# A change to a kernel

A Trainium2 kernel in Tile. Each change is traced through the code before it is run; then its result is given, and at the end why.

## The inputs

From the reference program:

~~~python
D_MODEL = 1024
BATCH = 1
SEQ = 1024
DEPTH = 1
D_MIX = D_MODEL
SB_HEAD_DIM = 64
SB_WIDTH = D_MIX // 2
SB_HEADS = SB_WIDTH // SB_HEAD_DIM
GDN_HEAD_DIM = 128
GDN_WIDTH = D_MIX - SB_WIDTH
GDN_HEADS = GDN_WIDTH // GDN_HEAD_DIM
CONV_WIDTH = 4
CHUNK = 64
BLOCK_Q = 128
EPS = 1e-6
IN_SPLITS = (SB_WIDTH, SB_WIDTH, SB_WIDTH, SB_WIDTH,
             GDN_WIDTH, GDN_WIDTH, GDN_WIDTH, GDN_WIDTH,
             GDN_HEADS, GDN_HEADS)
D_IN = sum(IN_SPLITS)
kernel_name = "hybrid_stickbreak_gated_deltanet_block"
_drawn_inputs = setup_inputs
def setup_inputs(seed: int = 0) -> dict:
    key = jax.random.key(seed)
    ks = jax.random.split(key, 10)
    f32 = jnp.float32
    x = jax.random.normal(ks[0], (BATCH, SEQ, D_MODEL), f32)
    norm1_w = 1.0 + 0.02 * jax.random.normal(ks[1], (DEPTH, D_MODEL), f32)
    w_in = jax.random.normal(ks[2], (DEPTH, D_MODEL, D_IN), f32) * D_MODEL ** -0.5
    sb_norm_w = 1.0 + 0.02 * jax.random.normal(ks[3], (DEPTH, SB_HEAD_DIM), f32)
    gdn_conv_w = jax.random.normal(ks[4], (DEPTH, CONV_WIDTH, 3 * GDN_WIDTH), f32) * CONV_WIDTH ** -0.5
    gdn_A_log = jnp.log(jax.random.uniform(ks[5], (DEPTH, GDN_HEADS), f32, 1.0, 16.0))
    dt = jnp.exp(jax.random.uniform(ks[6], (DEPTH, GDN_HEADS), f32, float(np.log(1e-3)), float(np.log(1e-1))))
    gdn_dt_bias = dt + jnp.log(-jnp.expm1(-dt))
    gdn_norm_w = 1.0 + 0.02 * jax.random.normal(ks[7], (DEPTH, GDN_HEAD_DIM), f32)
    w_out = jax.random.normal(ks[8], (DEPTH, D_MIX, D_MODEL), f32) * D_MIX ** -0.5
    final_norm_w = 1.0 + 0.02 * jax.random.normal(ks[9], (D_MODEL,), f32)
    return {"x": x, "norm1_w": norm1_w, "w_in": w_in, "sb_norm_w": sb_norm_w,
            "gdn_conv_w": gdn_conv_w, "gdn_A_log": gdn_A_log, "gdn_dt_bias": gdn_dt_bias,
            "gdn_norm_w": gdn_norm_w, "w_out": w_out, "final_norm_w": final_norm_w}
def setup_inputs(seed=0):
    import zlib
    import numpy as np
    out = dict(_drawn_inputs(seed))
    spreads = {}
    factors = {'norm1_w': 3.154, 'sb_norm_w': 6.45, 'gdn_norm_w': 7.69, 'final_norm_w': 2.846}
    for name, (base, spread) in spreads.items():
        noise = np.random.default_rng([zlib.crc32(name.encode()), seed]).standard_normal(out[name].shape)
        drawn = base * np.exp(spread * noise) if base else spread * noise
        out[name] = __import__('jax').numpy.asarray(drawn.astype(out[name].dtype))
    for name, factor in factors.items():
        out[name] = (out[name] * factor).astype(out[name].dtype)
    return out
~~~

## The kernel

This version passes the check below. Parts that the changes do not touch are left out, as marked.

~~~python
import heapq
from contextlib import ExitStack
import numpy as np
import concourse.bass as bass
import concourse.tile as tile
from concourse import mybir
from concourse.masks import make_identity
F32 = mybir.dt.float32
F32R = mybir.dt.float32r
I32 = mybir.dt.int32
AF = mybir.ActivationFunctionType
ALU = mybir.AluOpType
AX = mybir.AxisListType
P = 128
T = 1024
D = 1024
NB = T // P
NK = D // P
SBH = 8
SBD = 64
GH = 4
# ... lines 22 to 28 stand in the diff
def _rsqrt(V, pool, y, a, n, tag):
    u = pool.tile([P, n], F32, tag=tag, name=tag) if pool else tag
    V.tensor_scalar(y.bitcast(I32), a.bitcast(I32), -0.5, float(0x5F3759DF), ALU.mult, ALU.add)
    for _ in range(3):
        V.scalar_tensor_tensor(u, y, -0.5, y, ALU.mult, ALU.mult)
        V.tensor_tensor(u, u, a, ALU.mult)
        r = V.scalar_tensor_tensor(y, u, 1.5, y, ALU.add, ALU.mult)
    return r
def _rsqrt1(V, y, a, h, u):
    V.tensor_scalar(y.bitcast(I32), a.bitcast(I32), -0.5, float(0x5F3759DF), ALU.mult, ALU.add)
    V.tensor_scalar(h, a, -0.5, None, ALU.mult)
    for _ in range(3):
        V.scalar_tensor_tensor(u, y, h, y, ALU.mult, ALU.mult)
        V.scalar_tensor_tensor(y, u, 1.5, y, ALU.add, ALU.mult)
class Op:
    def __init__(self, eng, ins, cost, prio, seq, table):
        self.eng, self.ins, self.cost, self.prio, self.seq, self.table = eng, ins, cost, prio, seq, table
        self.waits, self.ready, self.end, self.users, self.followers, self.begun = 0, 0.0, None, [], [], False
        self.port, self.urgent = False, False
class Region:
    def __init__(self, shape, space, before):
        self.free = int(np.prod(shape[1:]))
        self.space = space
        n = 1 if space == bass.MemoryType.PSUM else 4 * self.free if space == "SB" else -(-self.free * shape[0] // 16)
        self.writer = np.full(n, -1, np.int64)
        self.mark = np.zeros(n, bool)
        self.reads, self.ops, self.before, self.prev, self.held = [], [], before, None, False
# ... lines 56 to 74 left out
    def __init__(self, ck, pool, space="SB", before=()):
        self.ck, self.pool, self.space, self.before = ck, pool, space, list(before)
        self.slots, self.all, self.last = {}, [], {}
# ... lines 78 to 83 left out
        slots = self.slots.setdefault(key, [])
        before = list(self.before)
# ... lines 86 to 91 left out
        self.last[key] = r
        slots.append(r)
        self.all.append(r)
        self.ck.regions[t.tensor.name] = r
        return t
    def room(self, tag, bufs):
        slots = self.slots.get(tag, ())
        return len(slots) < bufs or any(r.idle(self.ck.now) for r in slots)
    def ops(self):
        return [o for r in self.all for o in r.ops]
class Model:
    def __init__(self, engines):
        self.now, self.events, self.seq = 0.0, [], 0
        self.regions = {}
        self.heads = {e: [] for e in "VAGS"}
        self.busy = {e: False for e in "VAGS"}
        self.order = {e: [] for e in "VAGS"}
        self.pe, self.pe_busy, self.pe_began, self.table, self.dma = [], False, 0.0, None, 0.0
        self.prio, self.pe_rows = 0, 128
        self.held = {"V": 0.0, "G": 0.0}
        self.soon, self.eager, self.urgent = {e: {} for e in "VAGS"}, True, False
        for e, real in engines.items():
            setattr(self, e, Recorder(self, e, real))
# ... lines 115 to 117 left out
    def hold(self, held, *tiles):
        for t in tiles:
            self.regions[t.tensor.name].held = held
# ... lines 121 to 124 left out
    def record(self, eng, ins, outs, inputs, cost, table):
# ... lines 126 to 181 left out
        elif not op.waits:
# ... lines 183 to 196 left out
        u.ready = max(u.ready, t)
# ... lines 198 to 202 left out
    def finish(self, op):
        op.end = self.now
        for u in op.users:
            self.wake(u, op.end + self.hop(op, u))
        self.at(op.end + HOPS.get(op.eng + "P", 320), lambda: None)
# ... lines 208 to 212 left out
    def start(self, eng):
# ... lines 214 to 228 left out
        if op.port:
            wait = max(0.0, self.held["G" if eng == "V" else "V"] - self.now)
# ... lines 231 to 260 left out
    def __init__(self, model, eng, real):
        self.model, self.eng, self.real = model, eng, real
# ... lines 263 to 279 left out
    if eng == "V" and name in ("tensor_scalar", "tensor_copy") and outs[0].space != bass.MemoryType.PSUM and outs[0].shape[-1] % 2 == 0:
# ... lines 281 to 289 left out
def cost(eng, name, args, kw):
# ... lines 291 to 313 left out
        return 127 + 0.912 * n
    if name == "tensor_reduce":
        n = size(args[1])
# ... lines 317 to 322 stand in the diff
        self.waits, self.gate = [], None
    def ready(self, ck):
        if self.gate and not self.gate():
            return False
        return all(o.end is not None and o.end + HOPS.get(o.eng + "P", 320) <= ck.now for o in self.waits)
def interleave(ck, room, streams):
    while streams:
        now = []
        if not ck.pe:
            free = room()
# ... lines 333 to 340 left out
        ck.prio = s.other
# ... lines 342 to 354 left out
def block(tc, xT_d, x_d, n1_d, wE_d, wC_d, conv_d, alog_d, dtb_d, mixw_d, wo_d, fnw_d, out_d):
    nc = tc.nc
    ck = Model({"V": nc.vector, "A": nc.scalar, "G": nc.gpsimd, "P": nc.tensor, "S": nc.sync})
    V, A, G, TE, S = ck.V, ck.A, ck.G, ck.P, ck.S
    with ExitStack() as top:
        top.enter_context(tc.manual_schedule(engines={mybir.EngineType.PE}))
        def open_pool(name, space="SB", ctx=top, before=(), **kw):
            if space != "SB":
                kw["space"] = getattr(bass.MemoryType, space)
            return Pool(ck, ctx.enter_context(tc.tile_pool(name=name, bufs=1, **kw)), space, before)
        cst = open_pool("cst")
        dr = open_pool("dr", bass.MemoryType.DRAM)
        ps = open_pool("ps", bass.MemoryType.PSUM)
        def pst(tag, bufs):
            return ps.tile([P, 512], F32, tag=tag, bufs=bufs, name=tag)
        pp = lambda: pst("pp", 2)
        pc = lambda: pst("pc", 1)
        pz = lambda: pst("pz", 4)
        po = lambda: pst("po", 1)
        step = cst.tile([P, 512], F32, name="step")
        ident = step[:, 384:512]
        sel = cst.tile([P, P], F32, name="sel")
        conv = sel[:, 2:50].rearrange("p (a b) -> p a b", b=4)
        n1, mixw, rstd, rs8, ns8, al2 = [sel[:, 50 + 8 * i:58 + 8 * i] for i in range(6)]
        alog, dtb = al2[:, 0:GH], al2[:, GH:]
        rbc = cst.tile([P, T], F32, name="rbc")
# ... lines 381 to 385 left out
        rsg = cst.tile([P, GH, NB], F32, name="rsg")
# ... lines 387 to 392 left out
        v_s = dr.tile([NB, P, SBH, 2, SBD], F32R, name="v_s")
        gate_s = dr.tile([NK, P, T], F32, name="gate_s")
        o_s = dr.tile([4, P, T], F32, name="o_s")
        ss_s = dr.tile([4, 4, 2, 256], F32, name="ss_s")
        rs_s = dr.tile([4, 4, 2, 256], F32, name="rs_s")
        og_s = dr.tile([NB, P, GH, P], F32, name="og_s")
        cum_s = dr.tile([2, GH, NB, P], F32, name="cum_s")
        dt_s = dr.tile([GH, 2, P, 4, P], F32, name="dt_s")
        xd0 = dr.tile([32, 32], F32, name="xd0")
# ... lines 402 to 410 stand in the diff
        class Columns:
            def __init__(self, e):
                self.e, self.raw, self.hl = e, [], []
            def load(self):
                ck.prio, prio = WEIGHTS, ck.prio
                for u in range(2):
                    r = pr.tile([P, 512], F32, tag="wer", bufs=2, name="wer")
# ... lines 418 to 420 left out
            def split(self):
                ck.prio, prio = WEIGHTS, ck.prio
                r = self.raw[len(self.hl)]
                h = pr.tile([P, 4, P], F32R, tag="weh", bufs=3, name="weh")
                l = pr.tile([P, 4, P], F32R, tag="wel", bufs=3, name="wel")
                hf = h.rearrange("p k e -> p (k e)")
                A.activation(hf, r, AF.Copy)
                G.tensor_tensor(l.rearrange("p k e -> p (k e)"), r, hf.bitcast(F32), ALU.subtract)
                self.hl.append((h, l))
                ck.prio = prio
        def mm3(out, lh, ll, rh, rl, start, stop):
            TE.matmul(out, lh, rh, start=start, stop=False)
            TE.matmul(out, lh, rl, start=False, stop=False)
            TE.matmul(out, ll, rh, start=False, stop=stop)
        sm = at_.tile([P, 384], F32, tag="sg2", name="sm")
        ones, triu = [at_.tile([P, P * n], F32, tag=f"sg{n - 1}", name="one")[:, 0:P] for n in (1, 2)]
        ga = sm[:, 0:64].rearrange("p (b e) -> p b e", e=8)
# ... lines 438 to 441 left out
        G.affine_select(triu, ones, pattern=[[1, P]], compare_op=ALU.is_ge, fill=0.0, base=0, channel_multiplier=-1)
        def sums(tags):
            n = 3 - len(tags)
            t = [at_.tile([P, n, 512], F32R, tag=tag, bufs=bufs, name="xt") for tag, bufs in tags]
            return t[0][:, 0, :], t[-1][:, n - 1, :]
        rows = [("kh", 1), ("kl", 1), ("q2", 1), ("v2a", 2), ("v2a", 2), ("cc", 2), ("cc", 2), ("sg7", 1)]
        xt = {"2": [sums(t) for t in [[("ah", 2), ("al", 2)], [("ah", 2), ("al", 2)], [("sg6", 1), ("sg5", 1)], [("sg4", 1), ("sg3", 1)]]]}
        lower, upper = slice(0, 512), slice(512, T)
# ... lines 450 to 456 left out
            w = (pr if last else s0).tile([P, 264], F32, **(dict(tag="wel", bufs=3) if last else dict(tag="w", bufs=7)), name="w")
# ... lines 458 to 462 left out
        raw, cols0 = {}, {}
        korder = (0, 4, 1, 5, 2, 6, 3, 7)
        for k in korder:
# ... lines 466 to 473 left out
            if k > 3:
                A.activation(r[:, upper], r[:, upper], AF.Copy, scale=n1k)
                A.activation(xh[:, k, lower], r[:, lower], AF.Copy, scale=n1k)
# ... lines 477 to 483 stand in the diff
                bs = slice(b * P, (b + 1) * P)
                mm3(qp[b][:, 0:264], xh[:, k, bs], xl[:, k, bs], cols0[k][:, 0, :], cols0[k][:, 1, :], k == 0, k == 7)
        S.dma_start(alog, alog_d.partition_broadcast(P))
        S.dma_start(dtb, dtb_d.partition_broadcast(P))
        for b in range(6, NB):
            bs = slice(b * P, (b + 1) * P)
            for k in korder:
                mm3(qp[b][:, 0:264], xh[:, k, bs], xl[:, k, bs], cols0[k][:, 0, :], cols0[k][:, 1, :], k == 0, k == 7)
        for b in range(NB):
            tag, bufs = rows[b]
            xr = at_.tile([P, T], F32, tag=tag, bufs=bufs, name="xr")
# ... lines 495 to 500 left out
        ck.prio = RSTD
        V.tensor_scalar(ssx, ssx, 1.0 / D, EPS, ALU.mult, ALU.add)
        _rsqrt(V, None, rstd, ssx, NB, ux)
        ck.prio = 0
# ... lines 505 to 539 left out
            dg = at_.tile([P, 2, P], F32, tag="oe", bufs=2, name="dg")
# ... lines 541 to 551 left out
                pt = pr.tile([P, 264], F32, tag="weh", bufs=3, name="vr")
# ... lines 553 to 555 left out
        ck.eager = False
# ... lines 557 to 573 left out
        gd = open_pool("gd", ctx=gdn_ctx, before=s0.ops())
        gi, xinv = [], []
        def inverse_tiles():
            s1_ctx.close()
            gi.append(open_pool("gi", ctx=gdn_ctx, before=s1.ops(), side="right"))
# ... lines 579 to 583 left out
        flags = {"v0": True}
        gst = {}
# ... lines 586 to 623 left out
            cs = at_.tile([P, 2 * P], F32, tag="oe", bufs=2, name="cs")
# ... lines 625 to 644 left out
                lo = pr.tile([P, 512], F32R, tag="kt", bufs=2, name="kt")
                kt = lo.bitcast(F32)
                first(V.tensor_tensor, kt, pt, rbc[:, hs], ALU.mult)
                hi = pr.tile([P, 512], F32R, tag="sqh", bufs=1, name="sqh")
# ... lines 649 to 653 left out
        def q_evac(i):
            def evac(pt, half):
                hs = slice(half * 512, (half + 1) * 512)
                hi = pr.tile([P, 512], F32R, tag="sqh", bufs=1, name="sqh")
                lo = pr.tile([P, 512], F32R, tag="kt", bufs=2, name="kt")
                first(A.activation, hi, pt, AF.Copy)
                first(V.tensor_tensor, lo, pt, hi.bitcast(F32), ALU.subtract)
                S.dma_start(qk_s[i, 0, :, hs].bitcast(F32), hi.bitcast(F32))
                return S.dma_start(qk_s[i, 1, :, hs].bitcast(F32), lo.bitcast(F32))
            return evac
        gate7 = []
        def z_evac(i):
# ... lines 666 to 671 stand in the diff
                A.activation(zs, zt, AF.Sigmoid)
                r = G.tensor_tensor(zt, zt, zs, ALU.mult)
                if i == NK - 1:
                    gate7.append(zt)
                    return r
                return S.dma_start(gate_s[n, :, hs], zt)
# ... lines 678 to 714 left out
            def __init__(self, names):
                self.names = names
                self.evacs, self.hl, self.a, self.s = [], [], [], None
# ... lines 718 to 733 left out
            def sums(self):
                if self.s is None:
                    ck.prio, prio = BANK, ck.prio
                    a11, a12, a21, a22 = self.a
                    s1, s2 = self.s = [gd.tile([P, 512], F32, tag="at", bufs=2, turn=True, name="ws") for _ in range(2)]
                    ck.hold(True, s1, s2)
                    V.tensor_tensor(s1, a21, a22, ALU.add)
                    V.tensor_tensor(s2, a11, s1, ALU.subtract)
                    V.tensor_tensor(a21, a21, a11, ALU.subtract)
                    self.src = [a11, s2, a12, a21, a22, s1, s2]
                    ck.prio = prio
# ... lines 745 to 751 left out
                h = pr.tile([P, 4, P], F32R, tag="weh", bufs=3, name="weh")
                l = pr.tile([P, 4, P], F32R, tag="wel", bufs=3, name="wel")
# ... lines 754 to 787 left out
            def split(nxt, n):
                while nxt and len(nxt[1].hl) < n:
                    nxt[1].split()
# ... lines 791 to 898 left out
        def until(name):
            yield lambda: name in flags
            yield flags[name]
# ... lines 902 to 1010 left out
            at = gd.tile([P, 4, P], F32, tag="at", bufs=2, turn=True, name="at")
# ... lines 1012 to 1040 left out
            br = gi[0].tile([P, 32, 32], F32, tag="br", name="br")
# ... lines 1042 to 1061 left out
            wc = gi[0].tile([P, 8, 32], F32, tag="wc", name="wc")
# ... lines 1063 to 1115 left out
        def gdn_chain(h, g):
# ... lines 1117 to 1122 left out
            for j in range(4):
# ... lines 1124 to 1140 left out
                if c < NB - 1:
# ... lines 1142 to 1146 left out
                    else:
                        t_s = V.scalar_tensor_tensor(s_new, s_prev, gsc["egl"][:, h, c:c + 1], ds, ALU.mult, ALU.add)
                    yield None if pend else t_s
                if pend:
                    yield pend.pop()()
                def out(c=c, j=j, s_in=s_prev, vr=vr):
                    ob = pz()[:, 0:P]
# ... lines 1154 to 1160 stand in the diff
                    return t_s
                pend.append(out)
                if c < NB - 1:
# ... lines 1164 to 1166 left out
            gst[h]["state"] = s_prev
        hd = {}
        ccs = []
        def attention():
            yield lambda: "dec" in flags and "sums" in flags
            for i in range(2):
                ccs.append(at_.tile([P, T + 1], F32, tag="cc", bufs=2, name="cc"))
# ... lines 1174 to 1176 left out
                kh = at_.tile([P, T], F32R, tag="kh", name="kh")
                kl = at_.tile([P, T], F32R, tag="kl", name="kl")
                q2 = at_.tile([P, T], F32R, tag="q2", name="q2")
                v2 = at_.tile([P, NB, P], F32R, tag="v2a", bufs=2, name="v2a")
# ... lines 1181 to 1241 left out
                    ah = at_.tile([P, 512], F32R, tag="ah", bufs=2, name="ah")
                    al = at_.tile([P, 512], F32R, tag="al", bufs=2, name="al")
# ... lines 1244 to 1258 left out
                    oe = at_.tile([P, 2 * P], F32, tag="oe", bufs=2, turn=True, name="oe")
# ... lines 1260 to 1285 left out
        def factors():
            for heads, sums, quarters in ((slice(0, 3), "23", range(4)), (3, "32", range(3)), (3, "33", range(3, 4))):
# ... lines 1288 to 1290 left out
                pieces = lambda d: (d[heads, quarters[0]:quarters[-1] + 1].rearrange("p h t -> (p h t)") if heads == 3
                                    else d[heads].rearrange("j p h t -> (j p h t)")).rearrange("(q f) -> q f", f=m)
                yield S.dma_start(ss, pieces(ss_s))
                ck.urgent = True
                _rsqrt(V, None, rs, ss, m, us)
                ck.urgent = False
                r = S.dma_start(pieces(rs_s), rs)
                for j in range(3) if sums == "23" else [3]:
# ... lines 1299 to 1463 stand in the diff
                tc.add_manual_dep(b.ins, a.ins.name, order, reason="order")
def kernel(x, norm1_w, w_in, sb_norm_w, gdn_conv_w, gdn_A_log, gdn_dt_bias, gdn_norm_w, w_out, final_norm_w):
    import numpy as np
    import concourse.bacc as bacc
    from concourse.bass_utils import run_bass_kernel_spmd
    arrays = layout(x, norm1_w, w_in, sb_norm_w, gdn_conv_w, gdn_A_log, gdn_dt_bias, gdn_norm_w, w_out, final_norm_w)
    nc = bacc.Bacc("TRN2", target_bir_lowering=False, num_devices=1, dynamic_dma_scratch_size=1024)
    args = [nc.dram_tensor(n, a.shape, mybir.dt.from_np(a.dtype), kind="ExternalInput").ap() for n, a in arrays.items()]
    args.append(nc.dram_tensor("out", (T, D), F32, kind="ExternalOutput").ap())
# ... lines 1473 to 1486 left out
    mixw = np.stack([np.concatenate([sbw, sbw])] * 4 + [np.asarray(gdn_norm_w)[0]] * 4, axis=1)
# ... lines 1488 to 1490 left out
~~~

## The check

Each version is built for the chip and then run in the instruction-level simulator with its race detector on. The run must end, and the outputs must be finite and agree with the reference within bounds. A version can fail by a data race, a semaphore race, a deadlock, NaN or inf, wrong values, a read of memory that it has not written, or a refusal by the build. The simulator fills memory that was never written with NaN and refuses most reads of bytes that still belong to an earlier tile. Tile gives a tile its slot at its first write; tiles of one tag take their slots in the order in which the code first writes them, while other ready work may be reordered; a deadlock over slots is found when the kernel is built.

## Change 1, to the kernel above

~~~diff
--- before.py
+++ after.py
@@ -22,7 +22,7 @@
 EPS = 1e-6
 ORDER = "a0+a1 G01+G00 a2+a3 k0+k1 G02 G1 k2 G2 k3 G3 z0 z1 z2 z3 z4 z5 z6 z7".split()
 WINDOWS = 6
-OUT_WEIGHTS, DELTA, WEIGHTS, COMBINED, LATE, BANK, SPLIT, RSTD, WINDOW, OUTPUT, RESULT, DECAYS = -1, 0, 2, 3, 0.5, 5, 4, -0.5, 10, 12, 20, 25
+OUT_WEIGHTS, DELTA, WEIGHTS, COMBINED, LATE, BANK, SPLIT, RSTD, WINDOW, OUTPUT, RESULT, DECAYS, SUMS, SCALES, PIECES = -1, 0, 2, 3, 0.5, 5, 4, -0.5, 10, 12, 20, 25, 22, 21, 11
 HOPS = {"AV": 124, "AG": 145, "AA": 130, "VV": 124, "VA": 150, "VG": 200, "GV": 118, "GA": 150, "GG": 125, "PA": 156, "PV": 127,
         "PG": 156, "AP": 320, "VP": 320, "GP": 320, "SP": 970, "PS": 156}
 PORT = 60
@@ -317,6 +317,13 @@
     if name == "tensor_tensor_scan":
         return 60 + 2.09 * n
     return (130 if name in ("scalar_tensor_tensor", "tensor_scalar") and isinstance(args[2], bass.AP) else 69) + 1.04 * n
+class Halves:
+    def __init__(self, tiles):
+        self.tiles = tiles
+    def __getitem__(self, at):
+        p, k, cols = at
+        n = cols.start // 512
+        return self.tiles[n][p, k, cols.start - 512 * n:cols.stop - 512 * n]
 class Stream:
     def __init__(self, gen, prio, other):
         self.gen, self.prio, self.other = gen, prio, other
@@ -402,9 +409,10 @@
         at_ = open_pool("att", side="right")
         proj_ctx = top.enter_context(ExitStack())
         pr = open_pool("pr", side="right")
-        px = open_pool("px", ctx=proj_ctx, side="right")
-        xh = px.tile([P, NK, T], F32R, name="xh")
-        xl = px.tile([P, NK, T], F32R, name="xl")
+        pxu = open_pool("pxu", ctx=proj_ctx, side="right")
+        low_ctx = top.enter_context(ExitStack())
+        pxl = open_pool("pxl", ctx=low_ctx, side="right")
+        xh, xl = [Halves([p.tile([P, NK, 512], F32R, name=f"x{n}") for p in (pxl, pxu)]) for n in "hl"]
         s0_ctx, s1_ctx = [top.enter_context(ExitStack()) for _ in range(2)]
         s0 = open_pool("s0", ctx=s0_ctx)
         s1 = open_pool("s1", ctx=s1_ctx, side="right")
@@ -477,7 +485,7 @@
                 A.activation(xh[:, k, upper], r[:, upper], AF.Copy)
                 V.scalar_tensor_tensor(xl[:, k, lower], r[:, lower], n1k, xh[:, k, lower].bitcast(F32), ALU.mult, ALU.subtract)
                 V.tensor_tensor(xl[:, k, upper], r[:, upper], xh[:, k, upper].bitcast(F32), ALU.subtract)
-            for hs in () if k > 3 else (slice(0, T),) if k else (slice(0, 256), slice(256, 512), upper):
+            for hs in () if k > 3 else (lower, upper) if k else (slice(0, 256), slice(256, 512), upper):
                 A.activation(xh[:, k, hs], r[:, hs], AF.Copy, scale=n1k)
                 V.scalar_tensor_tensor(xl[:, k, hs], r[:, hs], n1k, xh[:, k, hs].bitcast(F32), ALU.mult, ALU.subtract)
             for b in range(6):
@@ -666,6 +674,8 @@
             n = (i + 4) % NK
             def evac(pt, half):
                 hs = slice(half * 512, (half + 1) * 512)
+                if i == NK - 1:
+                    ck.prio = LATE - 0.1
                 zt = pr.tile([P, 512], F32, tag="kt", bufs=2, name="zt")
                 first(V.tensor_tensor, zt, pt, rbc[:, hs], ALU.mult)
                 zs = pr.tile([P, 512], F32, tag="sqh", bufs=1, name="zs")
@@ -1154,7 +1164,12 @@
                     if c > 0:
                         TE.matmul(ob, kq[:, j, 1, :], s_in, start=True, stop=False)
                     TE.matmul(ob, at[:, j, :], vr, start=(c == 0), stop=True)
-                    oe = gi[0].tile([P, P], F32, tag="goe", name="goe")
+                    if h < GH - 1:
+                        oe = gi[0].tile([P, P], F32, tag="goe", name="goe")
+                    else:
+                        if c == 0:
+                            gst["oe"] = gi[0].tile([P, NB, P], F32, tag="br", name="goe")
+                        oe = gst["oe"][:, c, :]
                     A.activation(oe, ob, AF.Copy)
                     S.dma_start(og_s[c, :, h, :], oe)
                     A.activation(ob, ob, AF.Square, accum_out=ssg[:, h, c:c + 1])
@@ -1299,165 +1314,358 @@
                     for p in quarters:
                         flags[f"c{j}{2 * p}."] = flags[f"c{j}{2 * p + 1}."] = r
                 yield
-        wts = {}
+        ready, done, slots, xres, xraw = {}, set(), [], {}, {}
+        wmat, wready = {}, {}
+        f32 = lambda ap: ap.bitcast(F32)
         pools = {}
-        def wo_raw(k):
-            pool, tag, bufs = {4: (pools[0], "wor", 1), 5: (pools[0], "xr", 1), 6: (pools[0], "mh", 1), 7: (pools[0], "ml", 1),
-                               0: (at_, "v2a", 2), 1: (at_, "kh", 1), 2: (at_, "sg7", 1), 3: (at_, "v2a", 2)}[k]
-            r = pool.tile([P, D], F32, tag=tag, bufs=bufs, name="wor")
-            wts[k] = r
-            return S.dma_start(r, wo_d[k * P:(k + 1) * P, :])
-        def wo_split(k):
-            w, pool = wts[k], pools[k < 4]
-            wh, wl = [pool.tile([P, D], F32R, name=f"wo{n}{k}") for n in "hl"]
-            A.activation(wh, w, AF.Copy, scale=mixw[:, k:k + 1])
-            wts[k] = (wh, wl, V.scalar_tensor_tensor(wl, w, mixw[:, k:k + 1], wh.bitcast(F32), ALU.mult, ALU.subtract))
+        last_window, last_pair = f"s{SBH - 1}{NB - 1}", f"e{SBH - 1}{NB // 2 - 1}"
+        two = lambda ap: ap.rearrange("p (c n) -> p c n", c=2)
+        def quadrant(name, hi, lo, part=None):
+            for k in range(4) if part is None else part:
+                wmat[name, k] = (hi[:, k, :], lo[:, k, :])
         def out_weights():
             yield lambda: "g" in flags
             gdn_ctx.close()
-            pools[0] = open_pool("f0", before=gd.ops() + gi[0].ops())
-            flags["pool0"] = True
-            raws = [wo_raw(k) for k in range(4, NK)]
-            for k in range(4, NK):
-                yield raws[k - 4]
-                wo_split(k)
+            f0 = pools[0] = open_pool("f0", before=gd.ops() + gi[0].ops())
+            raws, todo = [], []
+            LOWS = {"T1": V, "T2": V, "T3": V, "T4": V}
+            wdh, wdl = [f0.tile([P, 4, D], F32R, name=f"wd{n}") for n in "hl"]
+            def row(k, pool=f0, tag="raw", bufs=6):
+                w = pool.tile([P, D], F32, tag=tag, bufs=bufs, name="wor")
+                ck.hold(True, w)
+                ck.prio = OUT_WEIGHTS
+                S.dma_start(w, wo_d[k * P:(k + 1) * P, :])
+                ck.prio = SCALES
+                r = A.activation(w, w, AF.Copy, scale=mixw[:, k:k + 1])
+                ck.prio = OUT_WEIGHTS
+                return w, r
+            def half(w):
+                return w[:, lower], w[:, upper]
+            def split_row(w, h, l, prio):
+                ck.prio = prio
+                A.activation(h, w, AF.Copy)
+                return V.tensor_tensor(l, w, h.bitcast(F32), ALU.subtract)
+            for k in range(4):
+                w = f0.tile([P, D], F32, tag="raw", bufs=6, turn=True, name="wor")
+                raws.append((w, S.dma_start(w, wo_d[(4 + k) * P:(5 + k) * P, :])))
+            for k, (w, r) in enumerate(raws):
+                yield r
+                sc = mixw[:, 4 + k:5 + k]
+                A.activation(wdh[:, k], w, AF.Copy, scale=sc)
+                wready["11", k] = wready["12", k] = V.scalar_tensor_tensor(wdl[:, k], w, sc, f32(wdh)[:, k], ALU.mult, ALU.subtract)
             flags["wo"] = True
-            yield lambda: f"s{SBH - 1}{NB - 1}" in flags
-            for k in (0, 1):
-                wo_raw(k)
+            for n, hs in ((1, lower), (2, upper)):
+                quadrant(f"1{n}", wdh[:, :, hs], wdl[:, :, hs])
+            wa = [row(k)[0] for k in (2, 3, 0, 1)]
+            yield lambda: last_window in flags
+            def pieces(k, tags):
+                h, l = [at_.tile([P, D], F32R, tag=tag, bufs=bufs, name="wa") for tag, bufs in tags]
+                w = wa[(2, 3, 0, 1).index(k)]
+                ck.prio = PIECES
+                A.activation(h, w, AF.Copy)
+                r = V.tensor_tensor(l, w, f32(h), ALU.subtract)
+                for n, hs in ((1, lower), (2, upper)):
+                    wmat[f"2{n}", k], wready[f"2{n}", k] = (h[:, hs], l[:, hs]), r
+                if k > 1:
+                    ck.hold(False, w)
+            def sums(w, u):
+                ck.prio = SUMS
+                (b11, b12), (b21, b22) = half(w), half(u)
+                for d, a, b, op in ((b11, b12, b11, ALU.subtract), (b12, b12, b22, ALU.subtract), (b22, b11, b22, ALU.subtract), (b21, b21, b22, ALU.add)):
+                    V.tensor_tensor(d, a, b, op)
+                return {"T2": b22, "T1": b11, "T3": b12, "T4": b21}
+            pieces(2, (("kh", 1), ("kl", 1)))
+            pieces(3, (("cc", 2), ("cc", 2)))
+            yield lambda: last_pair in flags
+            pieces(0, (("q2", 1), ("sg7", 1)))
+            pieces(1, (("v2a", 2), ("v2a", 2)))
+            for tags in (((at_, "ah", 2), (at_, "al", 2)),) * 2 + (((at_, "sg3", 1), (at_, "sg4", 1)), ((at_, "sg5", 1), (at_, "sg6", 1))):
+                slots.append([pool.tile([P, 512], F32R, tag=tag, bufs=bufs, name="mo") for pool, tag, bufs in tags])
             flags["late"] = True
-            yield lambda: f"e{SBH - 1}{NB // 2 - 1}" in flags
-            for k in (2, 3):
-                wo_raw(k)
+            wd = []
+            for k in range(2):
+                yield lambda: f0.room("raw", 6)
+                wd.append((row(4 + k)[0], wa[2 + k]))
+                t = sums(*wd[k])
+                todo.append((k, t))
+            flags["w0"] = True
+            def split_sums(k, t, *names):
+                ck.prio = SUMS
+                for name in names:
+                    h, l = wmat[name, k]
+                    A.activation(h, t[name], AF.Copy)
+                    wready[name, k] = LOWS[name].tensor_tensor(l, t[name], f32(h), ALU.subtract)
+            yield lambda: "z7.0" in flags
+            low_ctx.close()
+            f1 = open_pool("f1", before=pxl.ops())
+            for n in (2, 1):
+                quadrant(f"T{n}", *[f1.tile([P, 4, 512], F32R, name=f"wt{n}{m}") for m in "hl"])
+            for name in ("T2", "T1"):
+                for k in range(2):
+                    split_sums(*todo[k], name)
             yield lambda: "proj" in flags
             proj_ctx.close()
-            pools[1] = open_pool("f1", before=px.ops(), side="right")
-            for k in range(4):
-                ck.prio = LATE if k else OUT_WEIGHTS
-                wo_split(k)
-            fnw = wts["fnw"] = pools[1].tile([P, D], F32, name="fnw")
-            S.dma_start(fnw, fnw_d.partition_broadcast(P))
-            flags["fnw"] = True
-        ready = {}
+            f2 = open_pool("f2", before=pxu.ops(), side="right")
+            for n in (3, 4):
+                quadrant(f"T{n}", *[f2.tile([P, 4, 512], F32R, name=f"wt{n}{m}") for m in "hl"])
+            ck.prio = OUT_WEIGHTS
+            for tags in ((("weh", 3), ("wel", 3)),) * 3 + ((("kt", 2), ("kt", 2)),):
+                slots.append([pr.tile([P, 512], F32R, tag=tag, bufs=bufs, name="mp") for tag, bufs in tags])
+            xres["junk"], xres["fnw"] = pr.tile([P, 512], F32, tag="wer", bufs=2, name="junk"), two(rbc)
+            S.dma_start(rbc, fnw_d.partition_broadcast(P))
+            flags["end"] = True
+            for k in range(2):
+                split_sums(*todo[k], "T3", "T4")
+                ck.hold(False, *wd[k])
+            for k in range(2, 4):
+                pair = []
+                for n in (4 + k, k):
+                    yield lambda: f0.room("raw", 6)
+                    pair.append(row(n))
+                wd.append([p[0] for p in pair])
+                yield [p[1] for p in pair]
+                t = sums(*wd[k])
+                split_sums(k, t, "T2", "T1", "T3", "T4")
+                ck.hold(False, *wd[k])
+            flags["ts"] = True
+        def use(b, g):
+            if b < 2:
+                return 2 * (1 - g) + b
+            return 2 * b + 1 - g
+        def free(i):
+            return i % 8 < len(slots) and (i < 8 or i - 8 in done)
+        def slot(i):
+            return slots[i % 8]
+        def residual():
+            for b in range(NB):
+                yield lambda: ("w0" if b < 2 else "ts") in flags and "t33" in flags and pools[0].room("raw", 6)
+                x = pools[0].tile([P, D], F32, tag="raw", bufs=6, name="xr")
+                ck.hold(True, x)
+                S.dma_start(x, x_d[b * P:(b + 1) * P, :])
+                ready["x", b] = two(x)
+                xraw[b] = x
         def mixed_delta():
             for b in range(NB):
-                yield lambda: "wo" in flags and "rsg" in flags and "z3" in flags and (b < 2 or "late" in flags and f"e{SBH - 1}{NB // 2 - 1}" in flags) and (b < 3 or "fnw" in flags and f"m{b - 3}" in flags)
-                fi = pools[0]
-                mx = fi.tile([P, 512], F32, **(dict(tag="wor") if b % 3 == 2 else dict(tag="mx", bufs=2, turn=True)), name="mx")
-                gt = (at_.tile([P, 4, P], F32, tag="sg4", name="gt") if b % 3 == 2 else fi.tile([P, 4, P], F32, tag="gt", bufs=2, turn=True, name="gt"))
+                yield lambda: "wo" in flags and "rsg" in flags and "z3" in flags and pools[0].room("gt", 2) and (b < 2 or "t33" in flags) and (b < 2 or f"m{b - 2}" in flags)
+                mx = pools[0].tile([P, 512], F32, tag="mx", bufs=2, turn=True, name="mx")
+                gt = pools[0].tile([P, 512], F32, tag="gt", bufs=2, name="gt")
+                ck.hold(True, gt)
                 S.dma_start(mx, og_s[b].rearrange("p h d -> p (h d)"))
-                S.dma_start(gt, gate_s[4:8, :, b * P:(b + 1) * P].rearrange("k e t -> e k t"))
+                S.dma_start(gt.rearrange("p (k t) -> p k t", k=4), gate_s[4:8, :, b * P:(b + 1) * P].rearrange("k e t -> e k t"))
                 for g in range(GH):
                     gs = slice(g * P, (g + 1) * P)
                     r = A.activation(mx[:, gs], mx[:, gs], AF.Copy, scale=rsg[:, g, b:b + 1])
                 ready["mx", b] = (mx, gt)
-                flags[f"mx{b}1"] = r
+                flags[f"mx{b}"] = r
+        def load_attention():
+            for b in range(NB):
+                bs = slice(b * P, (b + 1) * P)
+                yield lambda: all(f"c{j}{b}." in flags for j in range(4)) and "wo" in flags and pools[0].room("oa", 2) and (b < 2 or f"l{b - 2}" in flags)
+                rb = pools[0].tile([P, 4, P], F32, tag="rb", bufs=2, turn=True, name="rb")
+                oa = pools[0].tile([P, 512], F32, tag="oa", bufs=2, name="oa")
+                ck.hold(True, oa)
+                for u in range(2):
+                    S.dma_start(rb[64 * u:64 * u + 64], rs_s[:, b // 2, u, (b % 2) * P:(b % 2) * P + P].unsqueeze(0).to_broadcast([SBD, 4, P]))
+                S.dma_start(oa.rearrange("p (j t) -> p j t", j=4), o_s[:, :, bs].rearrange("j r t -> r j t"))
+                ready["lo", b] = (oa, rb)
         def mixed_attention():
             for b in range(NB):
                 bs = slice(b * P, (b + 1) * P)
-                yield lambda: all(f"c{j}{b}." in flags for j in range(4)) and "z6" in flags and (b < 2 or f"l{b - 2}" in flags)
-                oa, rb, ga = [pools[0].tile([P, n, P], F32, tag=t, bufs=2, turn=True, name=t) for t, n in (("oa", 4), ("rb", 4), ("ga", 3))]
-                S.dma_start(oa, o_s[:, :, bs].rearrange("j r t -> r j t"))
-                for u in range(2):
-                    S.dma_start(rb[64 * u:64 * u + 64], rs_s[:, b // 2, u, (b % 2) * P:(b % 2) * P + P].unsqueeze(0).to_broadcast([SBD, 4, P]))
-                S.dma_start(ga, gate_s[0:3, :, bs].rearrange("k e t -> e k t"))
-                G.tensor_tensor(rb[:, 0:3, :], rb[:, 0:3, :], ga, ALU.mult)
+                yield lambda: ("lo", b) in ready and ("z7" if b % 2 else "z6") in flags
+                oa, rb = ready["lo", b]
+                for k0, n, tag in ((0, 2, "sg1"), (2, 1, "sg0")) if b % 2 else ((0, 3, "sg2"),):
+                    ga = at_.tile([P, n, P], F32, tag=tag, name="ga")
+                    S.dma_start(ga, gate_s[k0:k0 + n, :, bs].rearrange("k e t -> e k t"))
+                    G.tensor_tensor(rb[:, k0:k0 + n, :], rb[:, k0:k0 + n, :], ga, ALU.mult)
                 yield lambda: ("z7" if b >= 4 else "z7.0") in flags
                 ready["oa", b] = (oa, rb)
-                flags[f"oa{b}0"] = G.tensor_tensor(rb[:, 3, :], rb[:, 3, :], gate7[b // 4][:, (b % 4) * P:(b % 4) * P + P], ALU.mult)
-        def halves():
-            return [(0, 1), (1, 1), (0, 0), (1, 0)] + [(b, g) for b in range(2, NB) for g in (1, 0)]
+                flags[f"oa{b}"] = G.tensor_tensor(rb[:, 3, :], rb[:, 3, :], gate7[b // 4][:, (b % 4) * P:(b % 4) * P + P], ALU.mult)
+        def split(i, src, eng):
+            h, l = slot(i)
+            A.activation(h, src, AF.Copy)
+            ready[i] = eng.tensor_tensor(l, src, f32(h), ALU.subtract)
+        def plain():
+            return [(0, 1), (1, 1), (0, 0), (1, 0), (2, 1), (2, 0), (3, 1), (3, 0)]
         def prepare():
-            for b, g in halves():
-                bs = slice(b * P, (b + 1) * P)
+            def delta(b, out=None):
+                yield from until(f"mx{b}")
+                mx, gt = ready["mx", b]
+                yield lambda: ps.room("pz", 4)
+                tp = pz()
+                ck.hold(out is None, tp)
+                for j in range(4):
+                    TE.transpose(tp[:, j * P:(j + 1) * P], mx[:, j * P:(j + 1) * P], ident)
+                flags[f"m{b}"] = True
+                V.tensor_tensor(tp if out is None else out, tp, gt, ALU.mult)
+                return tp
+            def heads(b):
+                yield from until(f"oa{b}")
+                oa, rb = ready["oa", b]
+                V.tensor_tensor(oa, oa, rb.rearrange("p j t -> p (j t)"), ALU.mult)
+                flags[f"l{b}"] = True
+                return oa
+            for b, g in plain():
+                src = yield from (delta if g else heads)(b)
+                yield lambda: free(use(b, g))
+                split(use(b, g), src, V)
+                ck.hold(False, src)
                 if g:
-                    yield from until(f"mx{b}1")
-                    mx, gt = ready["mx", b]
-                    yield lambda: b == 0 or "late" in flags and (b < 2 or f"f{b - 2}" in flags)
-                    pool = (pools[0], at_)[b % 2]
-                    xr = pool.tile([P, D], F32, **(dict(tag="cc", bufs=2) if b % 2 else dict(tag="xr")), name="xr")
-                    S.dma_start(xr, x_d[bs, :])
-                    mh = pool.tile([P, NK, P], F32R, tag=("mh", "kl")[b % 2], name="mh")
-                    ml = pool.tile([P, NK, P], F32R, tag=("ml", "q2")[b % 2], name="ml")
-                    ready[b] = (mh, ml, xr)
-                    tp = pz()
-                    for j in range(4):
-                        TE.transpose(tp[:, j * P:(j + 1) * P], mx[:, j * P:(j + 1) * P], ident)
-                else:
-                    yield from until(f"oa{b}0")
-                    oa, rb = ready["oa", b]
-                mh, ml, xr = ready[b]
-                hv, lv = [t[:, 4 * g:4 * g + 4, :].rearrange("p k t -> p (k t)") for t in (mh, ml)]
-                fv = pools[0].tile([P, 512], F32, tag="mf", bufs=2, name="mf")
-                if g:
-                    V.tensor_tensor(fv, tp, gt.rearrange("p k t -> p (k t)"), ALU.mult)
-                    flags[f"m{b}"] = True
-                else:
-                    V.tensor_tensor(fv, oa.rearrange("p j t -> p (j t)"), rb.rearrange("p j t -> p (j t)"), ALU.mult)
-                    flags[f"l{b}"] = True
-                A.activation(hv, fv, AF.Copy)
-                ready[b, g] = G.tensor_tensor(lv, fv, hv.bitcast(F32), ALU.subtract)
+                    ck.hold(False, ready["mx", b][1])
+                yield
+            for p in range(2, 4):
+                u = 8 + 7 * (p - 2)
+                yield lambda: free(u)
+                a11 = yield from delta(2 * p)
+                ck.hold(False, ready["mx", 2 * p][1])
+                split(u, a11, V)
+                a12 = yield from heads(2 * p)
+                yield from until(f"mx{2 * p + 1}")
+                s3 = a21 = ready["mx", 2 * p + 1][1]
+                yield from delta(2 * p + 1, a21)
+                a22 = yield from heads(2 * p + 1)
+                def into(i, src, eng):
+                    yield lambda: free(i)
+                    split(i, src, eng)
+                su = pr.tile([P, 512], F32, tag="sqh", name="su")
+                ck.hold(True, su)
+                G.tensor_tensor(su, a21, a22, ALU.add)
+                V.tensor_tensor(s3, a21, a11, ALU.subtract)
+                if p == 2:
+                    yield from into(u + 1, a12, V)
+                yield from into(u + 4, su, V)
+                V.tensor_tensor(su, a11, su, ALU.subtract)
+                ck.hold(False, a11)
+                yield from into(u + 5, su, V)
+                G.tensor_tensor(su, a12, su, ALU.add)
+                for i, src in ((2, s3), (3, a22), (6, su)) if p == 2 else ((3, a22), (2, s3), (1, a12), (6, su)):
+                    yield from into(u + i, src, V)
+                ck.hold(False, su, a12, a22, s3)
                 yield
         def product():
-            ys = {}
-            for b, half in halves():
-                if b > 1 and half:
+            def term(pt, i, name, cols=slice(0, 512), start=True, stop=True):
+                yield lambda: i in ready and (name, 3) in wready
+                yield ready[i]
+                h, l = slot(i)
+                for k in range(4):
+                    yield wready[name, k]
+                    wh, wl = wmat[name, k]
+                    ks = slice(k * P, (k + 1) * P)
+                    mm3(pt, h[:, ks], l[:, ks], wh[:, cols], wl[:, cols], start and k == 0, stop and k == 3)
+            def finish(b, y, sy, last=False):
+                for n in range(2):
+                    A.activation(xres["junk"], y[:, n], AF.Square, scale=D ** -0.5, accum_out=sy[:, n:n + 1])
+                V.scalar_tensor_tensor(sy[:, 0:1], sy[:, 0:1], EPS, sy[:, 1:2], ALU.add, ALU.add)
+                ck.hold(False, xraw[b])
+                ry = pools[0].tile([P, 1], F32, tag="ry", bufs=2, name="ry")
+                _rsqrt1(V, ry, sy[:, 0:1], sy[:, 1:2], sy[:, 2:3])
+                if last:
+                    ck.prio, prio = LATE, ck.prio
+                    for n in range(2):
+                        (G, V)[n].tensor_tensor(y[:, n], y[:, n], xres["fnw"][:, n], ALU.mult)
+                        A.activation(y[:, n], y[:, n], AF.Copy, scale=ry[:, 0:1])
+                    ck.prio = prio
+                else:
+                    V.scalar_tensor_tensor(y, y, ry[:, 0:1], xres["fnw"], ALU.mult, ALU.mult)
+                S.dma_start(out_d[b * P:(b + 1) * P, :].rearrange("p (c n) -> p c n", c=2), y)
+                flags[f"f{b}"] = True
+            sums = lambda: pools[0].tile([P, 3], F32, tag="sy", bufs=2, name="sy")
+            bank, ys = {}, {}
+            for b, g in plain():
+                if b > 1 and g:
                     continue
-                yield lambda: (b, half) in ready
-                yield ready[b, half]
-                mh, ml, xr = ready[b]
-                last = b == NB - 1
-                parts = [slice(0, 512), slice(512, 768), slice(768, D)] if last else [slice(0, 512), slice(512, D)]
-                ks = [4, 5, 6, 7, 0, 1, 2, 3]
-                if b < 2:
-                    ks = ks[0:4] if half else ks[4:8]
-                if not half:
-                    yield lambda: "fnw" in flags
-                    y = pools[1].tile([P, D], F32, tag="y", bufs=2, name="y")
-                    sy = pools[1].tile([P, 3], F32, tag="sy", bufs=2, name="sy")
-                for n, k in [(n, k) for n in range(len(parts)) for k in ks]:
-                    if k < 4 and b == 0:
-                        yield wts[k][2]
-                    hs = parts[n]
-                    w = hs.stop - hs.start
-                    if k == 4:
-                        tag, bufs = ("pp", 2) if b > 1 else ("pz", 4) if b else (("po", "pc")[n], 1)
-                        yield lambda: ps.room(tag, bufs) and (b or f"e{SBH - 1}{NB // 2 - 1}" in flags)
-                        ys[b, n] = pst(tag, bufs)[:, 0:w]
-                    pt = ys[b, n]
-                    mm3(pt, mh[:, k, :], ml[:, k, :], wts[k][0][:, hs], wts[k][1][:, hs], k == 4, k == 3)
-                    if k == 3:
-                        V.tensor_tensor(y[:, hs], pt, xr[:, hs], ALU.add)
-                        if last:
-                            A.activation(xr[:, hs], y[:, hs], AF.Square, scale=D ** -0.5, accum_out=sy[:, n:n + 1])
-                            G.tensor_tensor(y[:, hs], y[:, hs], wts["fnw"][:, hs], ALU.mult)
-                            if n == 1:
+                for n in range(2):
+                    if g or b > 1:
+                        tag, bufs = ("pz", 4) if b == 1 else ("pp", 2) if b else (("po", "pc")[n], 1)
+                        yield lambda: ps.room(tag, bufs) and last_pair in flags
+                        bank[b, n] = pst(tag, bufs)
+                        ck.hold(True, bank[b, n])
+                    if b > 1:
+                        yield from term(bank[b, n], use(b, 1), f"1{n + 1}", stop=False)
+                        if n:
+                            done.add(use(b, 1))
+                    yield from term(bank[b, n], use(b, g), f"{2 - g}{n + 1}", start=bool(g), stop=not g)
+                    if not g:
+                        if not n:
+                            yield lambda: ("x", b) in ready
+                            ys[b] = ready["x", b]
+                        V.tensor_tensor(ys[b][:, n, :], bank[b, n], ys[b][:, n, :], ALU.add)
+                        ck.hold(False, bank[b, n])
+                    yield
+                done.add(use(b, g))
+                if not g:
+                    finish(b, ys[b], sums())
+            for p in range(2, 4):
+                last = p == 3
+                u, a, b = 8 + 7 * (p - 2), 2 * p, 2 * p + 1
+                plan = {"A": (0, "11"), "B": (1, "21"), "C": (5, "T2"), "D": (4, "T1"), "E": (2, "T3"), "F": (3, "T4"), "G": (6, "22")}
+                yield lambda: ("x", a) in ready and ("x", b) in ready
+                ya, yb = ready["x", a], ready["x", b]
+                add = lambda y, pt, eng=V: eng.tensor_tensor(y, pt, y, ALU.add)
+                for q in "ADCFEBG" if last else "ABCDEFG":
+                    i, wname = plan[q]
+                    tag, bufs = {"A": (("pc", "po")[p % 2], 1), "D": ("pz", 4), "G": ("pz", 4)}.get(q, ("pp", 2))
+                    yield lambda: ps.room(tag, bufs)
+                    pt = pst(tag, bufs)
+                    ck.hold(True, pt)
+                    if q == "G" and last:
+                        y, sy = ready["x", a], syl
+                        for n in range(2):
+                            cs = slice(256 * n, 256 * n + 256)
+                            yield from term(pt[:, cs], u + i, wname, cs)
+                            V.tensor_tensor(y[:, 1, cs], pt[:, cs], y[:, 1, cs], ALU.add)
+                            A.activation(xres["junk"][:, cs], y[:, 1, cs], AF.Square, scale=D ** -0.5, accum_out=sy[:, 1 + n:2 + n])
+                            G.tensor_tensor(y[:, 1, cs], y[:, 1, cs], xres["fnw"][:, 1, cs], ALU.mult)
+                            if not n:
                                 V.scalar_tensor_tensor(sy[:, 0:1], sy[:, 0:1], EPS, sy[:, 1:2], ALU.add, ALU.add)
+                            yield
+                        break
+                    yield from term(pt, u + i, wname)
+                    done.add(u + i)
+                    if q == "A":
+                        w = pr.tile([P, 512], F32, tag="wer", bufs=2, name="wc")
+                        add(ya[:, 0], pt)
+                        A.activation(w, pt, AF.Copy)
+                    elif q == "B":
+                        add(ya[:, 0], pt)
+                    elif q == "C":
+                        add(w, pt)
+                        add(ya[:, 1], w, G)
+                    elif q == "D":
+                        add(yb[:, 1], pt)
+                        add(ya[:, 1], pt)
+                    elif q == "E":
+                        add(w, pt)
+                        add(yb[:, 0], w, G)
+                        add(yb[:, 1], w, V if last else G)
+                    elif q == "F":
+                        add(yb[:, 0], pt)
+                    else:
+                        add(ya[:, 1], pt)
+                    ck.hold(False, pt)
+                    if q == ("E" if last else "F"):
+                        finish(b, ready["x", b], sums(), last)
+                    if last and q == "B":
+                        y, syl = ready["x", a], sums()
+                        A.activation(xres["junk"], y[:, 0], AF.Square, scale=D ** -0.5, accum_out=syl[:, 0:1])
+                        G.tensor_tensor(y[:, 0], y[:, 0], xres["fnw"][:, 0], ALU.mult)
                     yield
-                if half:
-                    continue
-                ry = pools[1].tile([P, 1], F32, tag="ry", bufs=2, name="ry")
-                os_ = slice(b * P, (b + 1) * P)
-                if last:
+                if not last:
+                    finish(a, ready["x", a], sums())
+                else:
+                    os_ = slice(a * P, (a + 1) * P)
+                    ry = pools[0].tile([P, 1], F32, tag="ry", bufs=2, name="ry")
                     V.tensor_tensor(sy[:, 0:1], sy[:, 0:1], sy[:, 2:3], ALU.add)
                     _rsqrt1(V, ry, sy[:, 0:1], sy[:, 1:2], sy[:, 2:3])
-                    A.activation(y[:, 0:512], y[:, 0:512], AF.Copy, scale=ry[:, 0:1])
-                    S.dma_start(out_d[os_, 0:512], y[:, 0:512])
-                    V.tensor_scalar(y[:, 512:D], y[:, 512:D], ry[:, 0:1], None, ALU.mult)
-                    S.dma_start(out_d[os_, 512:D], y[:, 512:D])
-                else:
-                    A.activation(xr, y, AF.Square, scale=D ** -0.5, accum_out=sy[:, 0:1])
-                    V.tensor_scalar(sy[:, 0:1], sy[:, 0:1], EPS, None, ALU.add)
-                    _rsqrt1(V, ry, sy[:, 0:1], sy[:, 1:2], sy[:, 2:3])
-                    V.scalar_tensor_tensor(y, y, ry[:, 0:1], wts["fnw"], ALU.mult, ALU.mult)
-                    S.dma_start(out_d[os_, :], y)
-                flags[f"f{b}"] = True
+                    A.activation(y[:, 0], y[:, 0], AF.Copy, scale=ry[:, 0:1])
+                    S.dma_start(out_d[os_, 0:512], y[:, 0])
+                    V.tensor_scalar(y[:, 1], y[:, 1], ry[:, 0:1], None, ALU.mult)
+                    S.dma_start(out_d[os_, 512:D], y[:, 1])
         fill = Stream(projections(), 100, RESULT)
         pre = Stream(delta_pre(), 0.7, DELTA + 0.7)
         interleave(ck, lambda: ps.room("pz", 4),
                    [Stream(delta_scan(), 0, DELTA), Stream(delta_solve(), 0.5, DELTA + 0.5), Stream(delta_blocks(), 0.6, DELTA + 0.6),
                     pre, Stream(delta_late(), 0.65, DELTA + 0.65), Stream(attention(), 9.995, WINDOW), Stream(out_weights(), -3, OUT_WEIGHTS), fill,
-                    Stream(mixed_delta(), -2, OUTPUT), Stream(mixed_attention(), -1.5, OUTPUT), Stream(factors(), -1, 4), Stream(prepare(), 50, DELTA), Stream(product(), 101, DELTA)])
+                    Stream(mixed_delta(), -2, OUTPUT), Stream(residual(), -1.2, OUTPUT + 1), Stream(load_attention(), -1.6, OUTPUT), Stream(mixed_attention(), -1.5, OUTPUT), Stream(factors(), -1, 4), Stream(prepare(), 50, DELTA), Stream(product(), 101, DELTA)])
         order = mybir.DependencyInfo(mybir.DependencyClass.NoSync, mybir.DependencyReason.DATA)
         for ops in ck.order.values():
             for a, b in zip(ops, ops[1:]):
~~~

### Trace

1. Hunks in order.
   - New priorities SUMS, SCALES, PIECES.
   - A `Halves` class.
   - `px` is split into `pxu` and `pxl`, each 2 tiles × 16 KiB.
   - The k < 4 split runs by `(lower, upper)`.
   - `z_evac` gains a priority for i = 7.
   - The last GDN head's `goe` moves into gi tag `br`.
   - The output product is rewritten: pools f0, f1, f2, eight operand slots, plain products for blocks 0–3, Winograd products for pairs (4,5) and (6,7), and reused tags in `at_` and `pr`.

2. `Halves`: `n = cols.start // 512`. Block 3 is 384:512, giving n = 0 and columns 384:512. Block 4 is 512:640, giving n = 1 and 0:128. The old `slice(0, T)` would have crossed the halves, but the loop now passes `(lower, upper)`. Other uses of xh are left out. On the printed uses it holds.

3. `br` for the last head: [P, 8, 128] is 4096 bytes, the same as `[P, 32, 32]`. Each c writes its own 512 bytes, and the DMA reads those. Whether another `br` is written later is left out.

4. Is the algebra right? `sums` gives b11 ← b12−b11 = T1, b12 ← b12−b22 = −T3, b22 ← T1−b22 = −T2, b21 ← b21−T2 = −T4.
   - The left side has s3 = a21−a11 (negated), su = a21+a22, then a11−su = −s2, then a12−s2 = s4.
   - The signs cancel in C and E, and F yields −P4 as needed.
   - ya0 gets P1+P2. ya1 gets P1+P6+P5+P3. yb0 gets P1+P6+P7−P4. yb1 gets P1+P6+P7+P5. These are the four blocks of the result.
   - The last pair's order A D C F E B G keeps `w` written at A before C and E. The values close.

5. Space in f0. Old: 16384 (wor, xr, mh, ml) + 23552 (mx, gt, oa, rb, ga, mf) + 32768 = 72704 bytes. New: raw 24576 + wd 32768 + four pairs of 4096 = 73728, plus about 128 for sy and ry. Growth is near 1.1 KiB; the total cannot be formed from the printed lines. f1 takes 32 KiB on the left once pxl's 32 KiB on the right is closed, and f2 replaces pxu.

6. Tag `raw`, six slots. After `w0` the held tiles are rows 0, 1, 4, 5, and x0 and x1 take the other two. Rows 6, 2, 7, 3 wait on `f0.room`, which opens after `split_sums(..., "T3", "T4")` and `ck.hold(False, *wd[k])`. x2 and later wait on "ts". No cycle appears here. The setter of "t33" is left out.

7. Operand slots. `use` gives 0..3 for blocks 0 and 1, then 4, 5, 6, 7, with (3,0) at 2·3+1 = 7. The pairs use 8..14 and 15..21. For p = 3 the numbers freed are 7 to 13, all consumed by blocks 3 and p = 2 products, whose inputs `prepare` emits earlier. Slot numbering by itself does not stall.

8. What memory backs slot 7? `((("weh", 3), ("wel", 3)),) * 3 + ((("kt", 2), ("kt", 2)),)` makes slot 7 two tiles of pr tag `kt`, which has two buffers, so it occupies both. Who holds them last? In `z_evac`, `zt = pr.tile([P, 512], F32, tag="kt", bufs=2, name="zt")`, and for i = 7 `gate7.append(zt)`, once per half. So gate7[0] and gate7[1] sit in the two `kt` buffers and are not stored to `gate_s`.

9. How long is gate7 read? `mixed_attention` multiplies `gate7[b // 4]` for every b, so gate7[0] serves b = 0..3 and gate7[1] serves b = 4..7. Slot 7 is first written by `split(use(b, g), ...)` for (3,0), the last plain entry. By then gate7[0]'s readers can all have been issued: block 3's load needs only l1.

10. For gate7[1], block 6 decides. `load_attention` needs `l4` and room in "oa" for b = 6. `flags["l4"]` is set in `heads(4)`, which `prepare` calls in the p = 2 loop, after the (3,0) split. Moreover oa4 is a12, held until `ck.hold(False, su, a12, a22, s3)` at the end of p = 2. So `rb` for block 6 and its gate7[1] read come strictly after slot 7's writes in the code. Block 7 likewise needs l5.

11. Could some schedule still close this?
   - A kt buffer is handed over only when every accessor of gate7[1] has finished, including the Pool multiplies for blocks 6 and 7.
   - The block 6 multiply needs `rb` and `oa` loaded into slots that blocks 4 and 5 vacate. Block 4's are vacated by V's `heads(4)` product, the later split of a12 and the Pool add that reads a12 after it.
   - `split(7)` writes both h (ScalarE) and l (VectorE). Whichever gets gate7[1]'s buffer waits for it, and l waits for h.
   - The per-engine order is fixed by `tc.add_manual_dep(b.ins, a.ins.name, order, ...)`. The A and V splits for p = 2 follow that write on the same queues, which the Trainium skill's PSUM page calls strict FIFO for ScalarE and VectorE.
   - So the split waits on gate7[1], gate7[1] on block 6's load, that load on p = 2's A and V work, and that work on the split. This is a cycle.

12. Does the old code share it? There, no `kt` tile is printed after z7; the operands came from pools[0] and `at_`. The conflict is new. A third `kt` buffer would break it, but every printed request has `bufs=2`.

13. Remaining places. `ga` in sg0..sg2 has n = 1, 2, 3 and fits the sizes P·(n+1). `rbc` is reloaded after "proj", behind its readers. `junk` and `w` share `wer` with two buffers; the rule choosing the slot is left out.

14. Weighing: the algebra, the numbering and the raw tiles close. The `kt` reuse under a live gate7[1] holds on every schedule that the printed lines allow. The forecast is a slot deadlock, found at the build, ahead of any value check. The main doubt is the left-out body of `Pool.tile`.

Verdict before the run: it deadlocks (chance of passing: 24 in 100).

### Result

The version deadlocked.

~~~text
DeadlockException: Deadlock detected!
Tile oa_7540 (needed by I-7543, InstDMACopy from kernel.py::266) is waiting for a slot of tag 'oa' (without tag= or offset=, a tile's tag is its name) of pool 'f0' (bufs=2); all of that tag's slots are held by oa_7365, oa_7443.
Tile mp_7246 (needed by I-7463, InstTensorTensor from kernel.py::266) is waiting for a slot of tag 'kt' of pool 'pr' (bufs=2); all of that tag's slots are held by mp_7245, zt_7219.
Tile pp_7625 (needed by I-7626, InstMatmult from kernel.py::266) is waiting for a slot of tag 'pp' (without tag= or offset=, a tile's tag is its name) of pool 'ps' (bufs=2); all of that tag's slots are held by pp_7519, pp_7566.
If the tiles on a line above must be live at the same time, raise bufs= for their tag or give some of them another tag.
  line 1681, in kernel: with tile.TileContext(nc, schedule_with_timeline_sim=True) as tc:
~~~

## Trying a fix

Steps 8 to 11 found it: zt_7219 is gate7[1], mp_7246 is slot 7's low half, mp_7245 already has gate7[0]'s buffer. The oa_7540 line (likely block 6) and the pp_7625 line are consequences. The repair must end gate7[1]'s hold on "kt" before blocks 6 and 7 load; storing it in gate_s does that.

~~~diff
--- before.py
+++ after.py
@@ -682,5 +682,5 @@
                 A.activation(zs, zt, AF.Sigmoid)
                 r = G.tensor_tensor(zt, zt, zs, ALU.mult)
-                if i == NK - 1:
+                if i == NK - 1 and not half:
                     gate7.append(zt)
                     return r
@@ -1479,6 +1479,11 @@
                     G.tensor_tensor(rb[:, k0:k0 + n, :], rb[:, k0:k0 + n, :], ga, ALU.mult)
                 yield lambda: ("z7" if b >= 4 else "z7.0") in flags
+                if b < 4:
+                    g7 = gate7[0][:, b * P:(b + 1) * P]
+                else:
+                    g7 = at_.tile([P, P], F32, tag="oe", bufs=2, turn=True, name="g7")
+                    S.dma_start(g7, gate_s[3, :, bs])
                 ready["oa", b] = (oa, rb)
-                flags[f"oa{b}"] = G.tensor_tensor(rb[:, 3, :], rb[:, 3, :], gate7[b // 4][:, (b % 4) * P:(b % 4) * P + P], ALU.mult)
+                flags[f"oa{b}"] = G.tensor_tensor(rb[:, 3, :], rb[:, 3, :], g7, ALU.mult)
         def split(i, src, eng):
             h, l = slot(i)
~~~

The second half leaves "kt" after its store to row 3 of gate_s, since (7 + 4) % 8 is 3. Blocks 4 to 7 reload 512 bytes into "oe", which adds no space; block 4 needs l2, hence mx2, which waits for t33, so attention has finished with that tag. Blocks 0 to 3 read gate7[0] before slot 7 is split. The remaining risk is a second slot cycle or a value fault that the deadlock hid. Chance of passing: 77 in 100.

The patched version passed the check.

The run confirms that freeing `gate7[1]`'s buffer cures the cycle, with no new fault in the check; the patched version was not run on a chip. "The repair must end gate7[1]'s hold" is too strong: step 12's third buffer would also break the cycle. The patch gives up keeping that half in SBUF, adding a store and four loads. That attention had finished with "oe" rests partly on left-out lines. The `oa_7540` line points to block 5, not block 6: the waiting split I-7463 reads block 3's `oa`, and block 2's readers come before it in the code on ScalarE and VectorE, so the two holders are blocks 3 and 4. The hold on "kt" therefore already stands in the way at block 5.

## Why change 1 failed

The deciding rule, from the message and the check's text, is that a tile gets its slot at its first write, and a slot is free only when all accesses of its holder are done, those written later in the code included. Before the change no printed line asked for a `kt` tile after the gate halves, so holding them to the last block kept nobody waiting.

On a chip. The build stops while the instructions are being ordered, so no program exists and nothing reaches a chip.

The trace in hindsight. The forecast was right, by the right cause. Steps 8 to 11 decided it.

Steps 1 and 2 leave out that k = 0 still passes three slices, each within one half.

Step 11 is false where it says that the block 6 multiply needs `oa`: it reads only `rb` and `gate7[1]`. Its wait through `rb` remains, since `rb` for block 6 takes a buffer that `heads(4)` must first read. Step 10 starts too late with block 6: block 5's `oa` load needs the buffer of block 3's `oa`, which the blocked split itself reads, and block 6's `rb` loads, which its multiply by `gate7[1]` needs, come after that load in the code on the same queue. Step 9's "needs only l1" leaves out the room in `oa` that block 3's load also needs. Step 13's P·(n+1) holds only with n as the number in the tag; with n = 1, 2, 3 as the tile's middle dimension the size is P·n.

Step 11 rested on engine order from left-out recorder code; the message names the `kt` and `oa` waits, not that order. Step 14's doubt about `Pool.tile` is settled for this cycle.

To carry over. When a change puts new tiles into a tag, find the accesses still to come of every tile that may hold one of its buffers, and check whether any of them waits on the new tile's first write or on work issued behind it.
